# A change to a kernel

A Trainium2 kernel in raw Bass. Each change is traced through the code before it is run; then its result is given, and at the end why.

## The inputs

From the reference program:

~~~python
D_MODEL = 1024
BATCH = 1
SEQ = 512
DEPTH = 2
MEM_LEN = 256
DA_HEADS = 8
DA_HEAD_DIM = 64
DA_V_DIM = 2 * DA_HEAD_DIM
DA_WIDTH = DA_HEADS * DA_V_DIM
QK_WIDTH = DA_HEADS * 2 * DA_HEAD_DIM
LAMBDA_INIT_SCALE = 0.1
CONV_WIDTH = 512
CONV_K = 3
MEM_HEADS = 4
MEM_HEAD_DIM = 128
MEM_WIDTH = MEM_HEADS * MEM_HEAD_DIM
N_BRANCH = 3
ROPE_THETA = 10000.0
Q_BLOCK = 128
N_EXPERTS = 16
N_GROUPS = 4
EXPERTS_PER_GROUP = N_EXPERTS // N_GROUPS
TOP_K = 2
D_FF_EXPERT = 512
EXPERT_BLOCK = 128
LN_EPS = 1e-5
RMS_EPS = 1e-5
DEEPNORM_ALPHA = (2 * DEPTH) ** 0.25
DEEPNORM_BETA = (8 * DEPTH) ** -0.25
IN_SIZES = (QK_WIDTH, QK_WIDTH, DA_WIDTH, CONV_WIDTH, CONV_WIDTH, CONV_WIDTH, MEM_WIDTH, N_BRANCH * D_MODEL)
IN_COLS = sum(IN_SIZES)
IN_SPLITS = tuple(sum(IN_SIZES[:i + 1]) for i in range(len(IN_SIZES) - 1))
DEPTH_2 = 1
RWKV_WIDTH = D_MODEL // 2
RWKV_HEAD = 64
RWKV_HEADS = RWKV_WIDTH // RWKV_HEAD
DECAY_RANK = 64
AAA_RANK = 64
GATE_RANK = 128
LNX_EPS = 64e-5
def setup_inputs(seed=0):
    out = dict(first_inputs(seed))
    for name, value in second_inputs(seed + 1).items():
        if name != "x":
            out[name + "_2"] = value
    return out
def setup_inputs(seed=0):
    import zlib
    import numpy as np
    out = dict(_drawn_inputs(seed))
    spreads = {}
    factors = {'lambda_q1': 5.809,
     'lambda_q2': 4.24,
     'lambda_k2': 4.194,
     'diff_subln_g': 8.0,
     'router_bias': 6.678,
     'b_gate_2': 8.0,
     'rwkv_w2_2': 8.0,
     'rwkv_lnx_b_2': 4.518,
     's5_a_re_2': 200.0,
     's5_b_glu_2': 8.0,
     'ffn_conv_b_2': 3.472,
     's5_a_im_2': 34.576,
     's5_b_re_2': 47.888,
     's5_b_im_2': 47.624,
     's5_c_re_2': 47.864,
     's5_c_im_2': 48.096,
     's5_log_step_2': 37.2}
    for name, (base, spread) in spreads.items():
        noise = np.random.default_rng([zlib.crc32(name.encode()), seed]).standard_normal(out[name].shape)
        drawn = base * np.exp(spread * noise) if base else spread * noise
        out[name] = __import__('jax').numpy.asarray(drawn.astype(out[name].dtype))
    for name, factor in factors.items():
        out[name] = (out[name] * factor).astype(out[name].dtype)
    return out
~~~

## The kernel

This version passes the check below. Parts that the changes do not touch are left out, as marked.

~~~python
from contextlib import ExitStack, nullcontext
import math
import numpy as np
import concourse.bass as bass
from concourse import mybir
F32 = mybir.dt.float32
I32 = mybir.dt.int32
ALU = mybir.AluOpType
ACT = mybir.ActivationFunctionType
AX = mybir.AxisListType.X
P = 128
SEQ = 512
D = 1024
KT = D // P
# ... lines 15 to 21 left out
E_N = 16
# ... lines 23 to 25 left out
N_BLOCKS = E_N + N_OVER
RING = 4
# ... lines 28 to 53 left out
    rows = np.stack([np.broadcast_to(t % 32 != 0, (P, SEQ)), np.broadcast_to(t, (P, SEQ))], 1)
    inv_freq = (10000.0 ** (-np.arange(0, 64, 2) / 64)).astype(np.float32)
    small = np.zeros((P, 64), np.float32)
# ... lines 57 to 65 left out
LAYER_EPS, CHANNEL_EPS, ROW_EPS = slice(22, 23), slice(23, 24), slice(31, 32)
OVER_START, HOME_SLOT = slice(24, 24 + N_OVER), slice(48, 64)
class Columns:
    def __init__(self, widths):
        self.at, n = {}, 0
        for name, w in widths:
            self.at[name] = (n, n + w)
            n += w
        self.total = n
# ... lines 75 to 141 left out
EXPERT_PART = {"gate": 0, "up": 1, "down": 2}
# ... lines 143 to 154 left out
    slot, earlier, filled, kept = [], [], [], {}
    last, total, turn = [None] * (RING + 3), [0] * (RING + 3), 0
# ... lines 157 to 165 left out
        kept = {at: until for at, until in kept.items() if until != n}
# ... lines 167 to 172 left out
        last[turn] = i
# ... lines 174 to 178 left out
    def __init__(self, ps, full, free):
        self.ps, self.full, self.free = ps, full, free
        self.uses, self.of, self.turn = [0] * 8, {}, 0
    def plan(self, key, bank=None):
        if bank is None:
            bank, self.turn = self.turn, (self.turn + 1) % 8
        self.of[key] = (bank, self.uses[bank])
        self.uses[bank] += 1
    def bank(self, key):
        return self.ps[self.of[key][0]]
    def vacant(self, key):
        b, n = self.of[key]
        return self.free[b], n
    def full_sem(self, key):
        return self.full[self.of[key][0]]
    def made(self, key):
        b, n = self.of[key]
        return self.full[b], n + 1
    def free_sem(self, key):
        return self.free[self.of[key][0]]
    def read_done(self, key):
        b, n = self.of[key]
        return self.free[b], n + 1
class Tally:
    def __init__(self, sem):
        self.sem, self.base, self.made = sem, 0, 0
    def up(self):
        self.made += 1
        return self.sem
    def at(self, n):
        return self.sem, self.base + n
    def last(self):
        return self.sem, self.made
class Machine:
    def __init__(self, nc, ctx, dram):
        self.nc, self.ctx, self.dram = nc, ctx, dram
        sb, sem = self.sb, self.sem
        self.const = sb("const", [P, len(CONST_NAMES), P])
        self.small = sb("small", [P, 64])
        self.par = sb("par", [P, PARAMS.total])
        self.wr = sb("wr", [P, KT, E_N])
        self.XT = sb("XT", [P, KT, SEQ])
# ... lines 221 to 223 left out
        self.B = [sb(f"B{i}", [P, KT, SEQ]) for i in range(6)]
        self.tmp = sb("tmp", [P, 4, SEQ])
        self.T = [self.tmp[:, i, :] for i in range(4)]
# ... lines 227 to 232 left out
        ps = [ctx.enter_context(nc.psum_tensor(f"bank{i}", [P, 512], F32)) for i in range(8)]
        self.banks = Banks(ps, [sem(f"bank_full{i}") for i in range(8)], [sem(f"bank_free{i}") for i in range(8)])
        self.ring_full = [sem(f"ring_full{i}") for i in range(RING + 3)]
        self.tallies = {}
        self.table_inputs, self.loaded, self.stored = sem("table_inputs"), sem("loaded"), sem("stored")
# ... lines 238 to 252 left out
    def sb(self, name, shape, dt=F32):
        return self.ctx.enter_context(self.nc.sbuf_tensor(name, shape, dt))
    def sem(self, name):
        return self.ctx.enter_context(self.nc.semaphore(name))
    def c(self, name):
        return self.const[:, CONST_NAMES.index(name), :]
    def p(self, name, i=None):
        a, b = PARAMS.at[name]
        return self.par[:, a:b] if i is None else self.par[:, a + i:a + i + 1]
    def spare_bank(self, *keys):
        used = [self.banks.of[key][0] for key in keys]
        return self.banks.ps[min(b for b in range(8) if b not in used)]
    def tally(self, name):
        if name not in self.tallies:
            self.tallies[name] = Tally(self.sem(name))
        return self.tallies[name]
# ... lines 269 to 333 left out
    def stage(self):
        for s in self.tallies.values():
            s.base = s.made
        return self.nc.Block()
class Opening:
    def __init__(self, m):
        self.m, self.ang, self.k, self.half = m, m.T[0], m.T[1], m.T[2]
# ... lines 341 to 346 left out
        step = m.tally("dve_step")
# ... lines 348 to 359 left out
        act.activation(self.half, self.ang, ACT.Sin, scale=0.5).then_inc(m.tally("half_sine").up(), 1)
    def cosines(self, dve):
        m = self.m
        step = m.tally("dve_step")
# ... lines 364 to 373 left out
        dve.tensor_tensor(products, lb[:, 0:8:2, :], lb[:, 1:8:2, :], ALU.mult).then_inc(m.tally("dve_step").up(), 1)
# ... lines 375 to 381 left out
        m, exps, step = self.m, self.m.v[:, 50:54], self.m.tally("dve_step")
# ... lines 383 to 393 left out
    dve.tensor_scalar(k[:, :], ang[:, :], 1.0 / (2.0 * math.pi), MAGIC, ALU.mult, ALU.add).then_inc(m.tally("dve_step").up(), 1)
    dve.wait_ge(*m.tally("dve_step").last())
    dve.tensor_scalar(k[:, :], k[:, :], -MAGIC, None, ALU.add).then_inc(m.tally("dve_step").up(), 1)
    dve.wait_ge(*m.tally("dve_step").last())
    for part in (TWO_PI_1, TWO_PI_2, TWO_PI_3):
        dve.scalar_tensor_tensor(ang[:, :], k[:, :], -part, ang[:, :], ALU.mult, ALU.add).then_inc(m.tally("dve_step").up(), 1)
        dve.wait_ge(*m.tally("dve_step").last())
    dve.tensor_scalar(ang[:, :], ang[:, :], 3.1415925, -3.1415925, ALU.min, ALU.max).then_inc(m.tally("dve_step").up(), 1)
# ... lines 402 to 405 left out
    bank = m.banks.bank(key)
    for k in range(kts):
        ins = pe.matmul(bank[:, :], w(k, col), rhs(k), start=k == 0, stop=k == kts - 1)
    ins.then_inc(m.banks.full_sem(key), 1)
def hold_clock(m, pe, bank, n):
    for _ in range(n):
        pe.matmul(bank[:, 0:P], m.c("ident"), m.c("ident"), start=True, stop=True)
# ... lines 413 to 418 left out
HALF = SEQ // 2
# ... lines 420 to 429 left out
    def __init__(self, m, x, token_sums):
        self.m, self.bk, self.x, self.T = m, m.banks, x, token_sums
        self.names = []
    def chunk(self, name, banks=(0, 1, 2, 3, 4, 5)):
        n = len(self.names)
        self.names.append(name)
        for at, kind in enumerate("xzw"):
# ... lines 437 to 448 left out
        made, x, T = self.m.tally("token_sums"), lambda k, n: quarter(self.x, k, n), self.T
# ... lines 450 to 456 left out
        m, made, w, s = self.m, self.m.tally("weight_sums"), lambda p, k: self.w(n, p, k), lambda q: self.s(n, q)
# ... lines 458 to 466 left out
    def multiply(self, pe, n, tokens_left=False, pause=None):
        m, bk, T, x = self.m, self.bk, self.T, lambda k, h: quarter(self.x, k, h)
# ... lines 469 to 533 left out
    def keep_first(self, eng, n, keep):
        for i in range(2):
            eng.wait_ge(*self.m.tally("p1").at(2 * n + i + 1))
            keep(eng, 0, 0, i, self.out("x", n, i)).then_inc(self.m.tally("p1_kept").up(), 1)
# ... lines 538 to 545 left out
    def last_quarter(self, eng, n, keep):
        for i in range(2):
            eng.wait_ge(*self.bk.made(self.key("x", n, i)))
            keep(eng, 1, 0, i, self.out("x", n, i)).then_inc(self.bk.free_sem(self.key("x", n, i)), 1)
    def add_sums(self, dve, n, dest, pause=None):
        m, bk = self.m, self.bk
# ... lines 552 to 576 left out
    def finished(self, eng, n, p, i):
        if p == 0:
            eng.wait_ge(*self.bk.read_done(self.key("z", n, i)))
            eng.wait_ge(*self.bk.read_done(self.key("w", n, i)))
        else:
            eng.wait_ge(*self.m.tally("corner").at(2 * n + i + 1))
            eng.wait_ge(*self.bk.read_done(self.key("x", n, i)))
def copy_to(dest):
    return lambda act, p, h, i, src: act.activation(dest(p, h, i), src, ACT.Copy)
# ... lines 586 to 588 left out
    bk = m.banks
    raw = [m.B[3], m.B[4]]
    out = [m.B[0], m.B[1]]
    seven = SevenProducts(m, m.XT, blocks(m.B[5][:, 0:4, :], m.B[5][:, 4:8, :]))
# ... lines 593 to 601 left out
        def _(pe):
            pe.wait_ge(m.x_loaded, 16)
            for n in range(6):
                seven.multiply(pe, n, tokens_left=n >= 4)
            if l == 0:
                pe.wait_ge(m.loaded, m.load_n)
        @block.gpsimd
        def _(pool):
            for n in range(6):
                seven.sum_weights(pool, n)
# ... lines 612 to 664 left out
    def __init__(self, m, l):
        self.m, self.l, self.bk = m, l, m.banks
        self.keys = m.B[5][:, 4:6, :].rearrange("p a (b t) -> p (a b) t", b=2)
        self.values = [m.B[5][:, 6 + j, :] for j in range(2)]
    def plan(self):
        for j in range(6):
            self.bk.plan(("mk", self.l, j), self.BANK)
# ... lines 672 to 674 left out
        m, l, bk = self.m, self.l, self.bk
        j, first = (i // 4, 2 * (i % 4)) if i < 16 else (4 + (i - 16) // 8, (i - 16) % 8)
# ... lines 677 to 681 left out
        bank, slot = bk.bank(("mk", l, j)), m.slot_of(name)[:, :].rearrange("p (k n) -> p k n", k=8)
# ... lines 683 to 698 left out
        bank = self.bk.bank(key)
        dest, made = (self.keys[:, j, :], bank[:, 0:MEM]) if j < 4 else (self.values[j - 4], bank[:, :])
        act.activation(dest, made, ACT.Copy).then_inc(self.bk.free_sem(key), 1)
def softmax_attention(m, l, kind, n_heads, comps, keys_of, score, values, out, scale, buf, mask, clear=False, beside=None):
    bk = m.banks
# ... lines 704 to 741 left out
                    ins.then_inc(bk.full_sem(key("T", u)), 1)
# ... lines 743 to 816 left out
                    dve.tensor_tensor(v[:, 24:26], v[:, 20 + s:22 + s], v[:, 46 + 2 * l:48 + 2 * l], ALU.mult).then_inc(m.tally("dve_step").up(), 1)
                    dve.wait_ge(*m.tally("dve_step").last())
                    dve.tensor_scalar(m.T[0][:, 0:nk], prob[i % 2][1][:, 0:nk], v[:, 25:26], None, ALU.mult).then_inc(m.tally("dve_step").up(), 1)
# ... lines 820 to 853 left out
                    act.activation(mixT[u % 2][:, 0:nk], bank[:, 0:nk], ACT.Copy).then_inc(bk.free_sem(key("T", u)), 1)
# ... lines 855 to 866 left out
        rows = slice(64 * c, 64 * c + 64)
# ... lines 868 to 873 left out
    bk = m.banks
    att, sq = m.B[3], m.B[4]
# ... lines 876 to 878 left out
    seven = SevenProducts(m, m.XT, blocks(m.B[2][:, 4:8, :], m.tmp[:, :, :]))
    place = lambda n: within(lambda c: dest[4 * n + c])
# ... lines 881 to 886 left out
        def _(pe):
            def mean_squares(half):
                for j in range(4 * half, 4 * half + 4):
                    pe.wait_ge(*m.tally("squares").at(j + 1))
                    pe.wait_ge(*bk.vacant(("rms", l, j)))
                    bank = bk.bank(("rms", l, j))
                    pe.matmul(bank[:, :], m.c("ones"), sq[:, j, :], start=True, stop=True).then_inc(bk.full_sem(("rms", l, j)), 1)
            for n in range(4):
                seven.multiply(pe, n, pause=(lambda: mean_squares(n)) if n < 2 else None)
# ... lines 896 to 918 left out
            dve.tensor_scalar(m.v[:, 32:33], m.p(f"subln{l}"), 1.0 - lam_init, None, ALU.mult).then_inc(m.tally("dve_step").up(), 1)
# ... lines 920 to 935 left out
                    dve.tensor_tensor(att[:, h, :], att[:, h, :], sq[:, h, :], ALU.mult).then_inc(m.tally("dve_step").up(), 1)
# ... lines 937 to 940 left out
                dve.tensor_tensor(zt, m.B[0][:, 4 + j, :], m.B[1][:, j, :], ALU.mult).then_inc(m.tally("dve_step").up(), 1)
                dve.wait_ge(*m.tally("dve_step").last())
                dve.tensor_scalar(y, zt, w(2), None, ALU.mult).then_inc(m.tally("dve_step").up(), 1)
                dve.wait_ge(*m.tally("dve_step").last())
                dve.scalar_tensor_tensor(y[:, 1:SEQ], zt[:, 0:SEQ - 1], w(1), y[:, 1:SEQ], ALU.mult, ALU.add).then_inc(m.tally("dve_step").up(), 1)
                dve.wait_ge(*m.tally("dve_step").last())
                dve.scalar_tensor_tensor(y[:, 2:SEQ], zt[:, 0:SEQ - 2], w(0), y[:, 2:SEQ], ALU.mult, ALU.add).then_inc(m.tally("dve_step").up(), 1)
                dve.wait_ge(*m.tally("dve_step").last())
                dve.tensor_tensor(y, y, m.B[0][:, j, :], ALU.mult).then_inc(m.tally("dve_step").up(), 1)
# ... lines 950 to 970 left out
        def _(pool):
            for n in range(4):
                seven.sum_weights(pool, n)
# ... lines 974 to 983 left out
class S5Tables:
# ... lines 985 to 1000 left out
        step = m.tally("dve_step")
# ... lines 1002 to 1013 left out
        for part in (TWO_PI_1, TWO_PI_2, TWO_PI_3):
# ... lines 1015 to 1023 left out
        act.activation(sh, t2, ACT.Sin, scale=0.5).then_inc(m.tally("s5_prepared").up(), 1)
    def constants(self, dve):
# ... lines 1026 to 1028 left out
        step = m.tally("dve_step")
# ... lines 1030 to 1062 left out
        part = [self.cnew[:, 512 * i:512 * i + 512].rearrange("p (s c) -> p s c", c=32) for i in range(3)]
# ... lines 1064 to 1075 left out
        step = m.tally("dve_step")
# ... lines 1077 to 1116 left out
def merge(m, l):
    bk = m.banks
    merged, sig = m.B[0], m.B[1]
# ... lines 1120 to 1124 left out
    place = within(lambda c: sig[:, c, :])
# ... lines 1126 to 1216 left out
def out_projection(m, l):
    seven = SevenProducts(m, m.B[0], blocks(m.B[2][:, 0:4, :], m.B[2][:, 4:8, :]))
    place = lambda n: within(lambda c: m.B[1][:, 4 * n + c, :])
# ... lines 1220 to 1226 left out
        def _(pe):
            for n in range(2):
                seven.multiply(pe, n)
        @block.gpsimd
        def _(pool):
            for n in range(2):
                seven.sum_weights(pool, n)
        @block.vector
        def _(dve):
            seven.sum_tokens(dve)
            for n in range(2):
                for part in (seven.keep_first, seven.keep_fifth, seven.keep_sixth):
                    part(dve, n, with_input(n))
                seven.add_sums(dve, n, place(n))
                seven.last_quarter(dve, n, with_input(n))
        m.issue_weights(block)
def norm_and_route(m, l):
# ... lines 1244 to 1256 left out
    first, second, both, rank = area(TT, E_N), area(TT, E_N), area(TT, E_N), area(TT, E_N)
# ... lines 1258 to 1273 left out
    t, unit, sq, rstd = m.B[1], m.B[2], m.B[4], m.T[1]
    gain, shift = m.p(f"ln1_g{l}"), m.p(f"ln1_b{l}")
# ... lines 1276 to 1556 left out
class CombineAndNorm:
    def __init__(self, m, l):
        self.m, self.l, self.bk = m, l, m.banks
        rows = lambda b: b[:, :, :].rearrange("p (t a) b -> p t (a b)", t=TT)
        self.x, self.g = rows(m.XT), [rows(m.B[4]), rows(m.B[5])]
        self.total, self.less_mean, self.spread, self.rstd = m.v[:, 56:64].rearrange("p (q h) -> p q h", h=2), m.v[:, 36:40], m.v[:, 50:54], m.v[:, 32:36]
        self.last_spread, self.last_rows = m.B[2][:, 6, :], m.B[3][:, 4:6, :]
        self.gain, self.shift = m.p(f"ln2_g{l}"), m.p(f"ln2_b{l}")
        self.act_tiles, self.dve_tiles = (0, 2, 4, 6), (1, 3, 5, 7)
    def plan(self):
        for q in range(TT):
            for h in range(2):
                self.bk.plan(("last", self.l, q, h), 2 * q + h)
        for j in range(KT):
            self.bk.plan(("fT", self.l, j), j)
# ... lines 1572 to 1577 left out
    def combine(self, dve):
        m, l, bk, step = self.m, self.l, self.bk, self.m.tally("dve_step")
        def gathered(q):
            rows, other = self.g[0][:, q, :], self.g[1][:, q, :]
# ... lines 1582 to 1629 left out
    def spreads(self, act):
# ... lines 1631 to 1637 left out
        for j in self.act_tiles:
            act.wait_ge(*self.bk.made(("fT", self.l, j)))
            act.activation(m.XT[:, j, :], self.bk.bank(("fT", self.l, j))[:, :], ACT.Identity, bias=self.shift[:, j:j + 1],
                           scale=self.gain[:, j:j + 1]).then_inc(self.bk.free_sem(("fT", self.l, j)), 1)
# ... lines 1642 to 1654 left out
def experts(m, l):
# ... lines 1656 to 1664 left out
    spare = bk.ps[7]
# ... lines 1666 to 1669 left out
    with m.stage() as block:
# ... lines 1671 to 1682 left out
        def _(pe):
# ... lines 1684 to 1716 left out
            def gate_and_up(q):
# ... lines 1718 to 1720 left out
                for what, kind in (("g", "gate"), ("u", "up")):
                    pe.wait_ge(*m.landed((kind, l, n)))
                    slot = m.slot_of((kind, l, n))[:, :].rearrange("p (k f) -> p k f", k=8)
                    pe.wait_ge(*bk.vacant((what, l, q)))
                    bank = bk.bank((what, l, q))
                    with if_used(pe, n, used.get(n)):
                        for k in range(KT):
                            ins = pe.matmul(bank[:, :], xbT[q % 2][:, k, :], slot[:, k, :], start=k == 0, stop=k == KT - 1)
                        if n < E_N:
                            ins.then_inc(bk.full_sem((what, l, q)), 1)
                    if n >= E_N:
                        signal(pe).then_inc(bk.full_sem((what, l, q)), 1)
# ... lines 1733 to 1849 left out
class Alternating:
    def __init__(self, sems):
        self.sems, self.base = sems, [0, 0]
    def of(self, n):
        return self.sems[n % 2]
    def at(self, n):
        return self.sems[n % 2], self.base[n % 2] + 16 * (n // 2 + 1)
    def advance(self, n):
        self.base = [self.base[0] + 16 * ((n + 1) // 2), self.base[1] + 16 * (n // 2)]
class MeanSquare:
    def __init__(self, m, tag, sq, partial, root, rstd):
        self.m, self.tag, self.sq, self.partial, self.root, self.rstd = m, tag, sq, partial, root, rstd
        m.banks.plan(("ms", tag))
        self.squared, self.summed = m.tally("squares_" + tag), m.tally("summed_squares_" + tag)
        self.rooted, self.ready = m.tally("roots_" + tag), m.tally("rstd_" + tag)
    def square(self, act, k, src):
        act.activation(self.sq[:, k, :], src, ACT.Square).then_inc(self.squared.up(), 1)
    def take_root(self, act):
        bk, key = self.m.banks, ("ms", self.tag)
        act.wait_ge(*bk.made(key))
        act.activation(self.root, bk.bank(key)[:, :], ACT.Ln, bias=self.m.small[:, CHANNEL_EPS]).then_inc(bk.free_sem(key), 1)
        act.wait_ge(*bk.read_done(key))
        act.activation(self.rstd, self.root, ACT.Exp, scale=-0.5).then_inc(self.ready.up(), 1)
    def multiply(self, pe, spare, ahead, middle, behind):
# ... lines 1874 to 1879 left out
        hold_clock(m, pe, spare, middle)
        pe.wait_ge(*self.summed.at(KT - 3))
        pe.matmul(bk.bank(key)[:, :], m.c("ones_over_d"), self.partial, start=False, stop=True).then_inc(bk.full_sem(key), 1)
        hold_clock(m, pe, spare, behind)
    def add_square(self, dve, k):
        dve.wait_ge(*self.squared.at(k + 1))
        if k > 3:
            dve.wait_ge(*self.summed.at(k - 3))
        dve.tensor_tensor(self.partial, self.sq[:, 2, :] if k == 3 else self.partial, self.sq[:, k, :], ALU.add).then_inc(self.summed.up(), 1)
    def invert(self, dve):
        dve.wait_ge(*self.ready.at(1))
def pre_norm(m, tag, gain):
    with m.stage() as block:
        mean = MeanSquare(m, tag, m.B[0], m.T[2], m.T[0], m.T[1])
        @block.gpsimd
        def _(pool):
            for dst, src in ((m.lora, m.dram["lora"]), (m.reset, m.dram["rows"][:, 0, :])):
                pool.dma_start(dst, src).then_inc(m.second_loaded, 16)
            pool.dma_start(m.dram["x_kept"], m.XT[:, :, :]).then_inc(m.second_stored, 16)
            pool.tensor_tensor(m.eye, m.c("ident")[:, 0:64], m.c("ident")[:, 64:P], ALU.add)
        @block.scalar
        def _(act):
            act.preload_act_table_set("natural_log_exp_and_others")
            for k in range(KT):
                mean.square(act, k, m.XT[:, k, :])
            mean.take_root(act)
        @block.tensor
        def _(pe):
            mean.multiply(pe, m.spare_bank(("ms", tag)), 12, 4, 26)
        @block.vector
        def _(dve):
            for k in range(3, KT):
                mean.add_square(dve, k)
            mean.invert(dve)
# ... lines 1914 to 1945 stand in the diff
                mean.add_square(dve, k)
            mean.invert(dve)
            scaled = m.tally("scaled_residuals")
            for k in range(KT + 1):
                if k < KT:
                    dve.tensor_tensor(src[:, k, :], src[:, k, :], m.T[1], ALU.mult).then_inc(scaled.up(), 1)
                if k:
# ... lines 1953 to 1965 stand in the diff
RW_BANKS, BU_BANKS, SY_BANK = (0, 1, 2, 3, 7), (4, 5), 6
DECAY = math.exp(-0.5)
def mixer(m):
    bk = m.banks
    h = lambda k: m.B[0][:, k, :]
# ... lines 1971 to 1976 left out
    square, pinv = m.XT[:, 0:4, :], m.XT[:, 4:8, :]
    raw, diff = [m.tmp[:, i, :] for i in range(4)] + [m.XT[:, 4 + i, :] for i in range(4)], [m.rotary[:, i, :] for i in range(2)]
# ... lines 1979 to 1981 left out
    place = lambda n: within(lambda c: u[:, c - 2, :] if n == 0 and c >= 2 else raw_of(n, c))
# ... lines 1983 to 1985 left out
    rows = lambda par: slice(64 * par, 64 * par + 64)
# ... lines 1987 to 1992 left out
    M, MT, TTr = pair(m.B[0], 4), pair(m.B[0], 6), pair(m.XT, 0)
    MkT, W1, U = pair(m.XT, 2), pair(m.XT, 4), pair(m.XT, 6)
# ... lines 1995 to 2012 left out
    with m.stage() as block:
# ... lines 2014 to 2022 left out
        def plan(*key):
            bk.plan(key, RW_BANKS[turn[0] % len(RW_BANKS)])
            turn[0] += 1
# ... lines 2026 to 2075 left out
        def _(pe):
            def s5():
                for s in range(n_s + 2):
# ... lines 2079 to 2093 left out
                    if s >= 3 and s % 2 == 1:
# ... lines 2095 to 2097 left out
                        for i in range(2):
                            for o in (s - 3, s - 2):
                                part = slice(32 * (o % 4), 32 * (o % 4) + 32)
# ... lines 2101 to 2164 left out
            def square_round(tg, rnd, par):
                if rnd == 0:
                    if par == 0:
                        pe.wait_ge(*bk.vacant(("sq", tg, rnd, par)))
# ... lines 2169 to 2171 left out
                else:
                    pe.wait_ge(*bk.read_done(("sq", tg, rnd - 1, par)))
                if 0 < rnd < 4:
                    pe.wait_ge(*bk.read_done(("sqT", tg, rnd - 1, par)))
                if rnd < 4:
                    pe.wait_ge(*bk.vacant(("sq", tg, rnd, par)))
# ... lines 2178 to 2180 left out
                    ins.then_inc(bk.full_sem(("sq", tg, rnd, par)), 1)
# ... lines 2182 to 2355 left out
        def _(act):
# ... lines 2357 to 2396 left out
            for tg in range(TT + 1):
                if tg < TT:
# ... lines 2399 to 2420 left out
                    for i in range(2):
                        first = (4 * tg + 2 * i) % 8
# ... lines 2423 to 2433 left out
            for j in range(CT):
                act.wait_ge(*bk.made(("glu", j)))
                act.activation(glu[:, j, :], bk.bank(("glu", j))[:, :], ACT.Sigmoid, bias=m.p("b_glu", j)).then_inc(bk.free_sem(("glu", j)), 1)
# ... lines 2437 to 2474 left out
        def _(dve):
# ... lines 2476 to 2520 left out
            whole = [False]
# ... lines 2522 to 2531 left out
            def shift(n):
                for c in range(2 if n == 0 else 4):
                    seven.finished(dve, n, c // 2, c % 2)
                    j = 4 * parts[n][2] + c
                    src, d = raw_of(n, c), diff[c % 2]
                    dve.tensor_tensor(d[:, 1:SEQ], src[:, 0:SEQ - 1], src[:, 1:SEQ], ALU.subtract)
                    dve.tensor_scalar(d[:, 0:1], src[:, 0:1], -1.0, None, ALU.mult).then_inc(step.up(), 1)
                    dve.wait_ge(*step.last())
                    dve.scalar_tensor_tensor(dest[j], d, m.p("shift_mu", j), src, ALU.mult, ALU.add).then_inc(m.tally("shifted_tile").up(), 1)
# ... lines 2541 to 2679 left out
                dve.tensor_tensor(glu[:, j, :], glu[:, j, :], u[:, j, :], ALU.mult)
        m.issue_weights(block)
def second_merge(m):
    bk = m.banks
    merged, sig = m.B[2], m.B[5]
# ... lines 2685 to 2690 stand in the diff
        for n in range(4):
            seven.chunk(("in2", 0, 5 + n))
            for b, j in jobs[4 * n:4 * n + 4]:
                bk.plan(("branch2", b, j), 6 + j % 2)
        @block.tensor
        def _(pe):
            for n in range(4):
                seven.multiply(pe, n)
                for b, j in jobs[4 * n:4 * n + 4]:
                    w = (("br_rwkv", "br_s5")[b], 0, 0)
                    pe.wait_ge(*m.landed(w))
                    project(m, pe, ("branch2", b, j), by1024(m.slot_of(w)), j, CT, rhs[b])
                    if j == KT - 1:
                        m.last_use(w, ("branch2", b, j))
        @block.scalar
        def _(act):
# ... lines 2707 to 2714 stand in the diff
                    act.activation(sig[:, c, :], sig[:, c, :], ACT.Sigmoid, bias=m.p("b_gate", 8 * b + j)).then_inc(m.tally("gates").up(), 1)
        @block.gpsimd
        def _(pool):
            for n in range(4):
                seven.sum_weights(pool, n)
        @block.vector
        def _(dve):
            seven.sum_tokens(dve)
            for n in range(4):
                seven.add_sums(dve, n, place)
                dve.wait_ge(*m.tally("gates").at(4 * n + 4))
                for c in range(4):
# ... lines 2727 to 2729 left out
                    if b == 0:
                        dve.tensor_tensor(merged[:, j, :], bank[:, :], sig[:, c, :], ALU.mult).then_inc(bk.free_sem(("branch2", b, j)), 1)
                        continue
                    t = sig[:, 4 + c, :]
                    dve.tensor_tensor(t, bank[:, :], sig[:, c, :], ALU.mult).then_inc(bk.free_sem(("branch2", b, j)), 1)
# ... lines 2735 to 2744 stand in the diff
        @block.tensor
        def _(pe):
            for n in range(2):
                seven.multiply(pe, n)
# ... lines 2749 to 2755 stand in the diff
            for n in range(2):
                seven.sum_weights(pool, n)
        @block.vector
        def _(dve):
# ... lines 2760 to 2765 stand in the diff
def ffn_up(m):
    n_chunks, bk = FF_T // 2, m.banks
    z_tiles = [m.B[5][:, i, :] for i in range(4)] + [m.tmp[:, i, :] for i in range(4)]
    z = lambda j, i, p: z_tiles[4 * (j % 2) + 2 * p + i]
    y = lambda i, p: m.B[5][:, 4 + 2 * i + p, :]
    seven = SevenProducts(m, m.B[0], blocks(m.B[1][:, 0:4, :], m.B[1][:, 4:8, :]))
    place = lambda j: within(lambda c: z_tiles[4 * (j % 2) + c])
    with m.stage() as block:
# ... lines 2774 to 2776 left out
        def _(pe):
            for j in range(n_chunks):
                seven.multiply(pe, j)
            hold_clock(m, pe, bk.ps[7], 26)
# ... lines 2781 to 2784 left out
        def _(act):
            for j in range(n_chunks):
                if j >= 2:
                    act.wait_ge(*m.tally("convolved").at(4 * (j - 1)))
                seven.keep_first(act, j, copy_to(place(j)))
                if j:
                    gelu(act, j - 1, 0)
                seven.keep_fifth(act, j, copy_to(place(j)))
                seven.keep_sixth(act, j, copy_to(place(j)))
                if j:
                    gelu(act, j - 1, 1)
                seven.last_quarter(act, j, copy_to(place(j)))
# ... lines 2797 to 2799 left out
        def _(pool):
            for j in range(n_chunks):
                seven.sum_weights(pool, j)
        @block.vector
        def _(dve):
            def convolve(j, i, p):
                col = 2 * j + i + FF_T * p
                w = lambda tap: m.p("ffn_conv_w", tap * 2 * FF_T + col)
                src, dst = z(j, i, p), y(i, p)
                seven.finished(dve, j, p, i)
                dve.tensor_scalar(dst, src, w(2), m.p("ffn_conv_b", col), ALU.mult, ALU.add).then_inc(m.tally("dve_step").up(), 1)
                dve.wait_ge(*m.tally("dve_step").last())
                dve.scalar_tensor_tensor(dst[:, 1:SEQ], src[:, 0:SEQ - 1], w(1), dst[:, 1:SEQ], ALU.mult, ALU.add).then_inc(m.tally("dve_step").up(), 1)
                dve.wait_ge(*m.tally("dve_step").last())
                dve.scalar_tensor_tensor(dst[:, 2:SEQ], src[:, 0:SEQ - 2], w(0), dst[:, 2:SEQ], ALU.mult, ALU.add).then_inc(m.tally("convolved").up(), 1)
# ... lines 2815 to 2833 left out
class DownProducts(SevenProducts):
    PIECES = (4, 4, 3)
    ORDER = ("first", "second", "fifth", "sixth", "seventh", "fourth", "third")
    def __init__(self, m):
        super().__init__(m, None, None)
        self.names = [("ffn_down", 0, n) for n in range(6)]
        self.token_blocks = [blocks(m.B[0][:, 0:4, :], m.B[0][:, 4:8, :]), blocks(m.B[5][:, 0:4, :], m.B[5][:, 4:8, :]),
                             blocks(m.tmp[:, :, :], m.memT[:, :, :].rearrange("p (a b) t -> p a (b t)", b=2))]
        for o in range(2):
            for at, kind in enumerate(self.ORDER):
                self.bk.plan(("fd", o, kind), (7 * o + at) % 8)
# ... lines 2845 to 2857 left out
    def accumulate(self, pe, o, c):
# ... lines 2859 to 2861 left out
        def product(kind, w, t):
# ... lines 2863 to 2866 left out
            for i in range(2):
                out, part = bank[:, HALF * i:HALF * i + HALF], slice(i * P, (i + 1) * P)
# ... lines 2869 to 2899 left out
    def made(self, o, kind):
        return self.bk.bank(("fd", o, kind))[:, :].rearrange("p (i t) -> p i t", i=2)
# ... lines 2902 to 2911 left out
    def combine(self, dve, o):
# ... lines 2913 to 2917 left out
        dve.wait_ge(*bk.read_done(("fd", o, "first")))
# ... lines 2919 to 2931 left out
def ffn_down(m):
    with m.stage() as block:
        seven = DownProducts(m)
        @block.tensor
        def _(pe):
            for o in range(2):
                for c in range(3):
                    seven.accumulate(pe, o, c)
        @block.gpsimd
        def _(pool):
            for n in range(6):
                seven.sum_weights(pool, n)
        @block.scalar
        def _(act):
            for o in range(2):
                seven.keep(act, o)
        @block.vector
        def _(dve):
            for c in range(3):
                seven.sum_hidden(dve, c)
            for o in range(2):
                seven.combine(dve, o)
        m.issue_weights(block)
def second_stages(m):
    yield lambda: pre_norm(m, "mix_pre", "norm_mix_pre")
# ... lines 2957 to 2963 stand in the diff
def second_block(m, stop=None):
    flat = m.memT[:, :, :].rearrange("p a b -> p (a b)")
    m.state = flat.rearrange("p (s c v) -> p s c v", s=8, v=64)
    m.lora = flat[:, 0:1024].rearrange("p (a b) -> p a b", a=2)
    m.reset = flat[:, 1280:1792]
    m.pc = m.v2[:, :].rearrange("p (g c) -> p g c", c=4)
    m.eye = m.wr[:, :, :].rearrange("p a b -> p (a b)")[:, 0:64]
    for i, stage in enumerate(second_stages(m)):
# ... lines 2972 to 2974 left out
        stage()
def store(m, src=None, name="out"):
    with m.stage() as block:
        @block.scalar
        def _(act):
            if src is not None:
                act.dma_start(m.dram[name], src).then_inc(m.stored, 16)
                m.store_n += 16
            act.wait_ge(m.stored, m.store_n)
            act.wait_ge(m.pool_dma, m.pool_n)
            for i in range(RING + 3):
                act.wait_ge(m.ring_full[i], max(f for f, at in zip(m.filled, m.slot_at) if at == i))
def program(nc, dram, stop=None):
    with ExitStack() as ctx:
        m = Machine(nc, ctx, dram)
# ... lines 2990 to 3085 left out
def host_arrays(i):
    i = {k: np.asarray(v) for k, v in i.items()}
    const, rows, small = constants()
    tiles = lambda a: np.ascontiguousarray(a.T.reshape(KT, P, -1).transpose(1, 0, 2))
# ... lines 3090 to 3105 left out
def kernel(**inputs):
# ... lines 3107 to 3110 left out
    dram = {k[3:]: nc.dram_tensor(k, v.shape, mybir.dt.from_np(v.dtype), kind="ExternalInput").ap()
            for k, v in arrays.items()}
    dram["slots_x"] = nc.dram_tensor("slots_x", (N_BLOCKS * P, D), F32, kind="Internal").ap()
    dram["slots_y"] = nc.dram_tensor("slots_y", (N_BLOCKS * P, D), F32, kind="Internal").ap()
    dram["h_kept"] = nc.dram_tensor("h_kept", (P, KT, SEQ), F32, kind="Internal").ap()
    dram["s5_tables"] = nc.dram_tensor("s5_tables", (4, P, 4096), F32, kind="Internal").ap()
    dram["s5_scaled_c"] = nc.dram_tensor("s5_scaled_c", (P, 1536), F32, kind="Internal").ap()
    dram["x_kept"] = nc.dram_tensor("x_kept", (P, KT, SEQ), F32, kind="Internal").ap()
    dram["out"] = nc.dram_tensor("out_xT", (P, KT, SEQ), F32, kind="ExternalOutput").ap()
# ... lines 3120 to 3123 left out
~~~

## The check

Each version is built for the chip and then run in the instruction-level simulator with its race detector on. The run must end, and the outputs must be finite and agree with the reference within bounds. A version can fail by a data race, a semaphore race, a deadlock, NaN or inf, wrong values, a read of memory that it has not written, or a refusal by the build. The simulator fills memory that was never written with NaN and refuses most reads of bytes that still belong to an earlier tile. The race detector takes semaphore waits and drains, with what follows from them, as order. Queue order serves between TensorE's matmuls and transposes, except in the row-tile case below; on another engine it does not order a compute instruction's write after an earlier compute instruction's read, whatever the distance. It also counts as data races, when nothing orders them, two engines on one PSUM bank and 32-partition quadrant, reads included; two matmuls from different row tiles of one tiling mode into one bank and quadrant; and two Pool instructions in which different Q7 cores both read or both write the same 16 partitions, the cores being counted from each operand's start partition. A wait on an engine's compute instruction covers its earlier compute instructions. Most reads of SBUF or PSUM bytes last written under another tensor's name are refused, padding included.

## Change 1, to the kernel above

~~~diff
--- before.py
+++ after.py
@@ -1914,32 +1914,22 @@
             for k in range(KT):
                 dve.scalar_tensor_tensor(m.B[0][:, k, :], m.XT[:, k, :], m.p(gain, k), m.T[1], ALU.mult, ALU.mult)
         m.issue_weights(block)
-def post_norm(m, tag, src, gain, sq, then=None):
+def post_norm(m, tag, src, gain, sq):
     with m.stage() as block:
         mean = MeanSquare(m, tag, sq, m.T[2], m.T[0], m.T[1])
-        follow = MeanSquare(m, then[0], m.B[0], m.T[2], m.T[0], m.T[3]) if then else None
         @block.scalar
         def _(act):
             act.preload_act_table_set("natural_log_exp_and_others")
             for k in range(KT):
                 mean.square(act, k, src[:, k, :])
             mean.take_root(act)
-            if follow:
-                for k in range(KT):
-                    act.wait_ge(*m.tally("residual_tiles").at(k + 1))
-                    follow.square(act, k, m.XT[:, k, :])
-                follow.take_root(act)
-            else:
-                for k in range(KT):
-                    act.wait_ge(*m.tally("residual_tiles").at(k + 1))
-                    act.dma_start(m.dram["out"][:, k, :], m.XT[:, k, :]).then_inc(m.stored, 16)
-                    m.store_n += 16
+            for k in range(KT):
+                act.wait_ge(*m.tally("residual_tiles").at(k + 1))
+                act.dma_start(m.dram["out"][:, k, :], m.XT[:, k, :]).then_inc(m.stored, 16)
+                m.store_n += 16
         @block.tensor
         def _(pe):
-            spare = m.spare_bank(("ms", tag), ("ms", then[0] if follow else tag))
-            mean.multiply(pe, spare, 9, 10, 14 if follow else 0)
-            if follow:
-                follow.multiply(pe, spare, 0, 24, 26)
+            mean.multiply(pe, m.spare_bank(("ms", tag)), 9, 10, 0)
         @block.vector
         def _(dve):
             for k in range(3, KT):
@@ -1953,13 +1943,6 @@
                     dve.wait_ge(*scaled.at(k))
                     dve.scalar_tensor_tensor(m.XT[:, k - 1, :], src[:, k - 1, :], m.p(gain, k - 1), m.XT[:, k - 1, :],
                                              ALU.mult, ALU.add).then_inc(m.tally("residual_tiles").up(), 1)
-            if follow:
-                for n in range(3, KT):
-                    follow.add_square(dve, n)
-                follow.invert(dve)
-                for k in range(KT):
-                    dve.wait_ge(*m.tally("residual_tiles").at(k + 1))
-                    dve.scalar_tensor_tensor(m.B[0][:, k, :], m.XT[:, k, :], m.p(then[1], k), m.T[3], ALU.mult, ALU.mult)
         m.issue_weights(block)
 PROJECTED = [12, 13, 14, 15, 16, 17, 4, 5, 6, 7, 0, 1, 2, 3, 8, 9, 10, 11]
 SHIFTED = [j for j in PROJECTED if j < 14]
@@ -2685,6 +2668,7 @@
     h = lambda k: m.B[0][:, k, :]
     rhs = [lambda k: m.B[1][:, k, :], lambda k: m.B[4][:, k, :]]
     jobs = [(b, j) for b in range(2) for j in range(KT)]
+    squares = [m.T[k] for k in range(4)] + [sig[:, k, :] for k in range(4, 8)]
     seven = SevenProducts(m, m.B[0], blocks(m.B[3][:, 0:4, :], m.B[3][:, 4:8, :]))
     place = within(lambda c: sig[:, c, :])
     with m.stage() as block:
@@ -2707,8 +2691,12 @@
             for n in range(4):
                 if n:
                     act.wait_ge(*bk.read_done(("branch2", *jobs[4 * n - 1])))
-                for part in (seven.keep_first, seven.keep_fifth, seven.keep_sixth, seven.last_quarter):
+                for part in (seven.keep_first, seven.keep_fifth, seven.keep_sixth):
                     part(act, n, copy_to(place))
+                if n == 0:
+                    for k in range(KT):
+                        act.activation(squares[k], m.XT[:, k, :], ACT.Square).then_inc(m.tally("residual_squares").up(), 1)
+                seven.last_quarter(act, n, copy_to(place))
                 for c in (2, 3, 0, 1):
                     b, j = jobs[4 * n + c]
                     seven.finished(act, n, c // 2, c % 2)
@@ -2735,10 +2723,126 @@
                     dve.wait_ge(*bk.read_done(("branch2", b, j)))
                     dve.tensor_tensor(merged[:, j, :], merged[:, j, :], t, ALU.add).then_inc(m.tally("dve_step").up(), 1)
                     dve.wait_ge(*m.tally("dve_step").last())
+                if n == 0:
+                    for k in range(1, KT):
+                        dve.wait_ge(*m.tally("residual_squares").at(k + 1))
+                        dve.tensor_tensor(squares[0], squares[0], squares[k], ALU.add).then_inc(m.tally("dve_step").up(), 1)
+                        dve.wait_ge(*m.tally("dve_step").last())
+        m.issue_weights(block)
+class TwoNorms:
+    EARLY, LATE = range(4), range(4, 8)
+    def __init__(self, m, rows, first, second):
+        self.m, self.rows, self.first, self.second = m, rows, first, second
+        self.residual_sum, self.square_sum, self.gained_sum, self.cross_sum = m.T
+        self.root, self.r1, self.mean, self.r2 = (m.B[2][:, i, :] for i in range(4))
+    def squares(self, act, tiles, before=lambda k: None):
+        m = self.m
+        for k in tiles:
+            before(k)
+            act.activation(m.B[3][:, k, :], self.rows[:, k, :], ACT.Square).then_inc(m.tally("row_squares2").up(), 1)
+        for k in tiles:
+            act.activation(m.B[5][:, k, :], self.rows[:, k, :], ACT.Square, scale=m.p(self.first, k)).then_inc(m.tally("gained_squares").up(), 1)
+    def crosses(self, dve, tiles, before=lambda k: None):
+        m = self.m
+        for k in tiles:
+            before(k)
+            dve.scalar_tensor_tensor(m.B[4][:, k, :], self.rows[:, k, :], m.p(self.first, k), m.XT[:, k, :],
+                                     ALU.mult, ALU.mult).then_inc(m.tally("crosses").up(), 1)
+    def early_sums(self, dve):
+        m, step = self.m, self.m.tally("dve_step")
+        for k in self.EARLY:
+            if k == 0:
+                continue
+            dve.wait_ge(*m.tally("row_squares2").at(k + 1))
+            dve.wait_ge(*m.tally("gained_squares").at(k + 1))
+            dve.wait_ge(*m.tally("crosses").at(k + 1))
+            for total, tiles in ((self.square_sum, m.B[3]), (self.gained_sum, m.B[5]), (self.cross_sum, m.B[4])):
+                dve.tensor_tensor(total, tiles[:, 0, :] if k == 1 else total, tiles[:, k, :], ALU.add).then_inc(step.up(), 1)
+            dve.wait_ge(*step.last())
+def two_norms(m, rows, first, second):
+    bk = m.banks
+    norms = TwoNorms(m, rows, first, second)
+    with m.stage() as block:
+        for what in ("residual", "square", "gained", "cross"):
+            bk.plan(("mean", what))
+        spare = m.spare_bank(*[("mean", what) for what in ("residual", "square", "gained", "cross")])
+        @block.tensor
+        def _(pe):
+            over_d = m.c("ones_over_d")
+            def whole(what, total):
+                pe.wait_ge(*bk.vacant(("mean", what)))
+                pe.matmul(bk.bank(("mean", what))[:, :], over_d, total, start=True, stop=True).then_inc(bk.full_sem(("mean", what)), 1)
+            def by_tiles(what, total, tiles, made):
+                pe.wait_ge(*bk.vacant(("mean", what)))
+                bank = bk.bank(("mean", what))
+                pe.matmul(bank[:, :], over_d, total, start=True, stop=False)
+                for n, k in enumerate(norms.LATE):
+                    pe.wait_ge(*m.tally(made).at(n + 1))
+                    ins = pe.matmul(bank[:, :], over_d, tiles[:, k, :], start=False, stop=k == KT - 1)
+                ins.then_inc(bk.full_sem(("mean", what)), 1)
+            whole("residual", norms.residual_sum)
+            by_tiles("square", norms.square_sum, m.B[3], "row_squares2")
+            by_tiles("gained", norms.gained_sum, m.B[5], "gained_squares")
+            pe.wait_ge(*m.tally("cross_sums").at(1))
+            whole("cross", norms.cross_sum)
+            hold_clock(m, pe, spare, 75)
+        @block.scalar
+        def _(act):
+            act.preload_act_table_set("natural_log_exp_and_others")
+            norms.squares(act, norms.LATE)
+            act.wait_ge(*bk.made(("mean", "square")))
+            act.activation(norms.root, bk.bank(("mean", "square"))[:, :], ACT.Ln, bias=m.small[:, CHANNEL_EPS]).then_inc(bk.free_sem(("mean", "square")), 1)
+            act.wait_ge(*bk.read_done(("mean", "square")))
+            act.activation(norms.r1, norms.root, ACT.Exp, scale=-0.5).then_inc(m.tally("first_root").up(), 1)
+            act.wait_ge(*m.tally("second_mean").at(1))
+            act.activation(norms.mean, norms.mean, ACT.Ln, bias=m.small[:, CHANNEL_EPS]).then_inc(m.tally("act_step").up(), 1)
+            act.wait_ge(*m.tally("act_step").last())
+            act.activation(norms.r2, norms.mean, ACT.Exp, scale=-0.5).then_inc(m.tally("second_root").up(), 1)
+        @block.vector
+        def _(dve):
+            step, scaled, kept = m.tally("dve_step"), m.tally("scaled_residuals"), m.tally("residual_tiles")
+            norms.crosses(dve, norms.LATE)
+            for n, k in enumerate(norms.LATE):
+                dve.wait_ge(*m.tally("crosses").at(n + 1))
+                ins = dve.tensor_tensor(norms.cross_sum, norms.cross_sum, m.B[4][:, k, :], ALU.add)
+                if k < KT - 1:
+                    ins.then_inc(step.up(), 1)
+                    dve.wait_ge(*step.last())
+            ins.then_inc(m.tally("cross_sums").up(), 1)
+            def scale(k):
+                dve.tensor_tensor(rows[:, k, :], rows[:, k, :], norms.r1, ALU.mult).then_inc(scaled.up(), 1)
+            dve.wait_ge(*m.tally("first_root").at(1))
+            for k in norms.EARLY:
+                scale(k)
+            mean = norms.mean
+            dve.wait_ge(*bk.made(("mean", "gained")))
+            dve.tensor_tensor(mean, bk.bank(("mean", "gained"))[:, :], norms.r1, ALU.mult).then_inc(bk.free_sem(("mean", "gained")), 1)
+            dve.wait_ge(*bk.read_done(("mean", "gained")))
+            dve.wait_ge(*bk.made(("mean", "cross")))
+            dve.scalar_tensor_tensor(mean, bk.bank(("mean", "cross"))[:, :], 2.0, mean, ALU.mult, ALU.add).then_inc(bk.free_sem(("mean", "cross")), 1)
+            dve.wait_ge(*bk.read_done(("mean", "cross")))
+            dve.tensor_tensor(mean, mean, norms.r1, ALU.mult).then_inc(step.up(), 1)
+            dve.wait_ge(*step.last())
+            dve.wait_ge(*bk.made(("mean", "residual")))
+            dve.tensor_tensor(mean, bk.bank(("mean", "residual"))[:, :], mean, ALU.add).then_inc(bk.free_sem(("mean", "residual")), 1)
+            dve.wait_ge(*bk.read_done(("mean", "residual")))
+            dve.tensor_scalar(mean, mean, 0.0, None, ALU.max).then_inc(m.tally("second_mean").up(), 1)
+            for k in norms.LATE:
+                scale(k)
+            for k in range(KT + 1):
+                if k < KT:
+                    dve.wait_ge(*scaled.at(k + 1))
+                    dve.scalar_tensor_tensor(m.XT[:, k, :], rows[:, k, :], m.p(first, k), m.XT[:, k, :], ALU.mult, ALU.add).then_inc(kept.up(), 1)
+                if k:
+                    if k == 1:
+                        dve.wait_ge(*m.tally("second_root").at(1))
+                    dve.wait_ge(*kept.at(k))
+                    dve.scalar_tensor_tensor(m.B[0][:, k - 1, :], m.XT[:, k - 1, :], m.p(second, k - 1), norms.r2, ALU.mult, ALU.mult)
         m.issue_weights(block)
 def second_out(m):
     seven = SevenProducts(m, m.B[2], blocks(m.B[3][:, 0:4, :], m.B[3][:, 4:8, :]))
     place = lambda n: within(lambda c: m.B[1][:, 4 * n + c, :])
+    norms = TwoNorms(m, m.B[1], "norm_mix_post", "norm_ffn_pre")
     with m.stage() as block:
         for n in range(2):
             seven.chunk(("out2", 0, n))
@@ -2749,7 +2853,10 @@
         @block.scalar
         def _(act):
             for n in range(2):
-                for part in (seven.keep_first, seven.keep_fifth, seven.keep_sixth, seven.last_quarter):
+                seven.keep_first(act, n, copy_to(place(n)))
+                if n:
+                    norms.squares(act, norms.EARLY, lambda k: seven.finished(act, 0, k // 2, k % 2))
+                for part in (seven.keep_fifth, seven.keep_sixth, seven.last_quarter):
                     part(act, n, copy_to(place(n)))
         @block.gpsimd
         def _(pool):
@@ -2760,6 +2867,9 @@
             seven.sum_tokens(dve)
             for n in range(2):
                 seven.add_sums(dve, n, place(n))
+                if n == 0:
+                    norms.crosses(dve, norms.EARLY, lambda k: seven.finished(dve, 0, k // 2, k % 2))
+                    norms.early_sums(dve)
         m.issue_weights(block)
 def hidden_tile(m, j):
     return m.B[2 + j // 8][:, j % 8, :]
@@ -2957,7 +3067,7 @@
     yield lambda: mixer(m)
     yield lambda: second_merge(m)
     yield lambda: second_out(m)
-    yield lambda: post_norm(m, "mix_post", m.B[1], "norm_mix_post", m.B[3], ("ffn_pre", "norm_ffn_pre"))
+    yield lambda: two_norms(m, m.B[1], "norm_mix_post", "norm_ffn_pre")
     yield lambda: ffn_up(m)
     yield lambda: ffn_down(m)
     yield lambda: post_norm(m, "ffn_post", m.B[1], "norm_ffn_post", m.B[2])
~~~

### Trace

1. Hunks, in the diff's order.
   - `post_norm` loses `follow` (T[3], B[0], the `then` banks).
   - `second_merge` gains `squares` over T[0..3] and sig[4..7] (sig is B[5]). ACT writes eight Squares of XT at n == 0, with tally `residual_squares`. DVE folds them into T[0].
   - `TwoNorms` names T[0..3] as totals, B[2][0..3] as roots, and B[3], B[5], B[4] for row squares, gained squares and crosses.
   - `two_norms` is a new stage with four "mean" banks and a spare bank.
   - `second_out` gains early ACT squares at n == 1, and DVE crosses and sums at n == 0.
   - `second_stages` swaps one call.

2. `post_norm`: the remaining call is "ffn_post", which never had `then`. Its old path ran `spare_bank` on the same key twice and `multiply(..., 9, 10, 0)`, so the new text does the same work. The removed waits served only `follow`.

3. `second_merge`, reading XT. Is the residual back in XT by then? The `mixer` stage uses XT as scratch, and `pre_norm` stores `x_kept`. The old `post_norm` read XT as the residual with no load wait printed in it, and the printed lines of the stages between show none either. The reload and its wait therefore fall in lines left out, most naturally of the mixer. Nothing printed contradicts the new read.

4. `second_merge`, the values. ACT writes squares[0..7]. DVE at k = 1 waits `residual_squares.at(2)`, which covers tiles 0 and 1; at k = 7 it waits at(8). Each add waits `step.last()` before the next, so T[0] accumulates in order.
   - Is sig[4..7] overwritten early? `t = sig[:, 4 + c, :]` is written only for b == 1, so n ≥ 2, on DVE after those waits.
   - `place` touches sig[0..3] only. The token sums lie in B[3], away from tmp.

5. `second_merge`, progress. DVE waits for eight Squares that ACT issues after `keep_sixth` and before `last_quarter`. DVE's n == 0 `add_sums` and gate work come before the new wait, and ACT needs nothing from the folding. The Squares do not depend on it, so no cycle appears in printed lines.

6. `second_out`, DVE side at n == 0. After `add_sums`, `crosses` waits `finished(dve, 0, k // 2, k % 2)`: read_done of z and w for p = 0, corner and x read_done for p = 1. Those are chunk 0's results in B[1][0..3]. B[4][0..3] held second_merge's right-hand operand, and that stage is over. `early_sums` then waits row squares and gained squares from ACT for k = 1, 2, 3.

7. `second_out`, could those waits deadlock? ACT makes the squares after `keep_first(act, 1)`, which waits `p1` at 3 and 4. PE's first product of chunk 1 needs the x banks, which ACT's `last_quarter` of chunk 0 frees before that. `add_sums(0)` is already issued on DVE. No loop closes.

8. `second_out`, the destinations of the early ACT squares. The line is `act.activation(m.B[3][:, k, :], self.rows[:, k, :], ACT.Square)` for k = 0..3. The same stage has `seven = SevenProducts(m, m.B[2], blocks(m.B[3][:, 0:4, :], m.B[3][:, 4:8, :]))`, whose third argument is `token_sums`. So B[3][0..3] is written while it may hold operands of the products.
   - How much of B[3] do the sums fill? The seven-product scheme needs four token sums, each a quarter of x: 4 tiles by 256 columns. Four quarters are 8 tiles by 512, all of B[3]. Tiles 0..3 then hold two of the four.

9. Has PE finished with those sums when ACT writes? `sum_tokens(dve)` runs once, before the loop over n, so chunk 1 reuses the same B[3] data. ACT's waits before the first Square are `p1.at(3)`, `p1.at(4)` and chunk 0's `finished`. They cover PE's chunk 0 reads and chunk 1's first product.
   - The body of `multiply` is left out, so the order must be read from its consumers. `keep_first` copies x banks into quarter (0, 0) and raises `p1_kept`. `last_quarter` later reads the same x banks (`self.key("x", n, i)`) through `bk.made` into quarter (1, 0). PE therefore adds further products to x after `p1_kept`.
   - In a seven-product scheme that quarter needs the sixth and seventh products, which multiply weight sums by token sums. `DownProducts.ORDER`, the subclass, also puts "first" before "fifth", "sixth", "seventh".
   - ACT itself still has `keep_fifth`, `keep_sixth` and `last_quarter` of chunk 1 to do.

10. Does any wait between ACT's Squares and PE's later chunk 1 reads order them? ACT waits on nothing PE signals after p1, and ACT moves on directly from `keep_first` to `squares`. PE's wait on `p1_kept`, if it is what gates the x bank, points the wrong way: it releases PE before the Squares, so PE reads B[3][0..3] while ACT writes them. The Trainium skill's architecture page states that engines run in parallel and that unsynchronised access to one memory is a real hazard. The only escape is a `multiply` that finishes every product from tiles 0..3 before p1, which the consumers' order makes unlikely.

11. The gained squares go to B[5][0..3], gates of the stage before. Crosses go to B[4]; totals to T[1..3], whose squares were folded in the previous stage. None of these is an operand of chunk 1.

12. `two_norms`, PE and ACT. "square" adds the early total and tiles 4..7, with `row_squares2.at(1..4)` counted from the stage base. "gained" does likewise. `spare_bank` avoids all four planned banks. Square, Ln and Exp use fp32 operands with [P, 1] scale or bias. ACT's in-place Ln on `mean` waits `second_mean`, and Exp waits `act_step`.

13. `two_norms`, DVE. The cross chain waits `step.last()` between adds, and its last add raises `cross_sums`. `scale` rewrites rows after `first_root`, which follows ACT's row reads on a waited completion; DVE's own row reads are covered by `crosses`. Scaled counts run tiles 0..7 in order, so `scaled.at(k + 1)` matches. Each vector instruction takes at most one PSUM tensor input. The algebra is r1·(r1·gained + 2·cross) + residual, which is the mean square of the new residual. B[0] is written last and read next stage.

14. Weighing. The algebra, totals and bank plans hold. The clash of early row squares with `second_out`'s token sums in B[3][0..3] has no ordering wait in printed lines, and rests only on the left-out `multiply` using sums after p1. The forecast is that the race detector would report ACT's write against PE's reads, before any wrong values are compared.

Verdict before the run: it fails with a data race (chance of passing: 17 in 100).

### Result

The version failed with a data race.

~~~text
RaceCondition: Single-core race (core 0)
WRITE(B3) without proper synchronization with prior op READ(B3) which is PE instruction #7029, but this WRITE is only synchronized with PE instructions through #7024.
Prior Instruction I-22880 :  PE Matmult wait:S[bank_free3]>=177 out=[dt.float32@bank3_set:[[512, 128], [1, 256]]] in=[dt.float32@B3_set:[[4096, 128], [1, 256]], dt.float32@ring0_set+128:[[4096, 128], [1, 128]]] start_tensor_calc=True stop_tensor_calc=False tile_size=(128, 128) tile_position=(0, 0) 
Current Instruction I-22964 : ACT Activation wait:S[bank_free4]>=166 out=[dt.float32@B3_set:[[4096, 128], [1, 512]]] in=[dt.float32@B1_set:[[4096, 128], [1, 512]], 0, 1, 0] func=ActivationFunctionType.Square  update:S[row_squares2]++1
~~~

## Trying a fix

Steps 8 to 10 found this: PE #7029 reads token sums in `B3` tile 0, while ACT's Square, I-22964, writes there, synchronized only through #7024. Early row squares need a buffer idle throughout `second_out`. `B[0]` serves; waiting for PE would cost the intended early squares.

~~~diff
--- before.py
+++ after.py
@@ -2740,5 +2740,5 @@
         for k in tiles:
             before(k)
-            act.activation(m.B[3][:, k, :], self.rows[:, k, :], ACT.Square).then_inc(m.tally("row_squares2").up(), 1)
+            act.activation((m.B[0] if k in self.EARLY else m.B[3])[:, k, :], self.rows[:, k, :], ACT.Square).then_inc(m.tally("row_squares2").up(), 1)
         for k in tiles:
             act.activation(m.B[5][:, k, :], self.rows[:, k, :], ACT.Square, scale=m.p(self.first, k)).then_inc(m.tally("gained_squares").up(), 1)
@@ -2757,5 +2757,5 @@
             dve.wait_ge(*m.tally("gained_squares").at(k + 1))
             dve.wait_ge(*m.tally("crosses").at(k + 1))
-            for total, tiles in ((self.square_sum, m.B[3]), (self.gained_sum, m.B[5]), (self.cross_sum, m.B[4])):
+            for total, tiles in ((self.square_sum, m.B[0]), (self.gained_sum, m.B[5]), (self.cross_sum, m.B[4])):
                 dve.tensor_tensor(total, tiles[:, 0, :] if k == 1 else total, tiles[:, k, :], ALU.add).then_inc(step.up(), 1)
             dve.wait_ge(*step.last())
~~~

`B[0]` was read in `second_merge`; `second_out` names `B[1]`, `B[2]` and `B[3]` for its products, and `two_norms` writes `B[0]` only at its end. `early_sums` follows the new address, and the late squares keep `B[3][4..7]`. No count or allocation changes. What remains is a fault in `two_norms` that the first race hid; its printed waits appear complete, so a pass is likely. Chance of passing: 88 in 100.

The patched version passed the check.

The run confirms that with the early row squares in `B[0]` the race is gone and no second fault shows in the simulator; the patched version was not run on a chip. The patch cures the fault: writer and reader no longer share bytes. It adds no wait and keeps the early squares in `second_out`. "Waiting for PE would cost the intended early squares" is not shown: no version with such a wait was run. That `B[0]` is idle throughout `second_out` rests in part on left-out lines of `SevenProducts` and `issue_weights`; the run found no clash there.

## Why change 1 failed

The deciding rule is the check's: a write on one engine must be ordered, by waits or drains, after another engine's earlier reads of the same bytes. The Trainium skill's architecture page calls unsynchronised access to one memory a real hazard, so a chip could multiply overwritten sums; not run there. Before the change, `second_out` put no squares in `B[3]`; `post_norm` wrote them there only in the next stage, after these products.

The trace in hindsight. The forecast was right. Steps 8 to 10 decided it. Step 10 rested on the left-out `multiply`; the message settles that doubt. Step 3, on XT's reload, also rested on left-out lines; the patched version keeps that read unchanged and passes in the simulator. Step 11's placing of gained squares in B[5] and crosses in B[4] likewise stands unchanged in the patched version. Step 12 is wrong on the operands, though nothing turned on it: only the gained Squares take a [P, 1] scale and the Lns a [P, 1] bias, while the Exps take the immediate -0.5 and the row Squares take neither.

To carry over. When work is moved into an earlier stage, compare its destination with every buffer that the stage still uses, those handed to its helper objects included. Where bytes are shared, order the write after the last earlier read of them, not only after the first product, or give it other bytes.
